# A change to a kernel

A Trainium2 kernel in raw Bass. Each change is traced through the code before it is run; then its result is given, and at the end why.

## The inputs

From the reference program:

~~~python
D_MODEL = 1024
BATCH = 1
SEQ = 512
DEPTH = 1
GRID_W = 64
CTX_LEN = 256
D_MIX = D_MODEL
SSD_WIDTH = D_MIX // 2
SSD_HEADDIM = 64
SSD_HEADS = SSD_WIDTH // SSD_HEADDIM
SSD_GROUPS = 2
HEADS_PER_GROUP = SSD_HEADS // SSD_GROUPS
SSD_STATE = 128
SSD_CONV = 3
SSD_CHUNK = 128
XBC_WIDTH = SSD_WIDTH + 2 * SSD_GROUPS * SSD_STATE
FNET_WIDTH = D_MIX // 4
FNET_GROUPS = 4
FNET_GDIM = FNET_WIDTH // FNET_GROUPS
POOL_WINDOWS = (2, 4, 8, 16)
POOL_WIDTH = D_MIX // 4
POOL_GDIM = POOL_WIDTH // len(POOL_WINDOWS)
D_FF = 256 * ((8 * D_MODEL // 3 + 255) // 256)
FFN_CONV = 3
OFF_Z = 0
OFF_XBC = OFF_Z + SSD_WIDTH
OFF_DT = OFF_XBC + XBC_WIDTH
OFF_FNET = OFF_DT + 2 * SSD_HEADS
OFF_POOL = OFF_FNET + FNET_WIDTH
N_IN = OFF_POOL + POOL_WIDTH
ALPHA = (2.0 * DEPTH) ** 0.25
BETA = (8.0 * DEPTH) ** -0.25
EPS = 1e-6
DEPTH_2 = 2
BLOCK = 128
WINDOW = 128
ROPE_BASE = 10000.0
N_MOD = 6
D_FF_2 = 4 * D_MODEL
A_HEADS = 4
A_HEAD_DIM = D_MODEL // 8
A_GATES = 4 * A_HEADS
def setup_inputs(seed=0):
    out = dict(first_inputs(seed))
    for name, value in second_inputs(seed + 1).items():
        if name != "x":
            out[name + "_2"] = value
    return out
def setup_inputs(seed=0):
    import zlib
    import numpy as np
    out = dict(_drawn_inputs(seed))
    spreads = {}
    factors = {'ctx': 8.0,
     'c_ctx': 8.0,
     'b_ada': 3.841,
     'ssd_conv_b': 8.0,
     'ssd_d': 8.0,
     'ssd_norm_w': 4.563,
     'pool_scale': 7.954,
     'ffn_conv_b': 8.0,
     'norm1_g_2': 3.568,
     'mlstm_norm_g_2': 8.0,
     'swa_q_norm_g_2': 8.0,
     'swa_k_norm_g_2': 8.0,
     'swa_sink_2': 8.0,
     'c_q_norm_g_2': 8.0,
     'c_k_norm_g_2': 8.0}
    for name, (base, spread) in spreads.items():
        noise = np.random.default_rng([zlib.crc32(name.encode()), seed]).standard_normal(out[name].shape)
        drawn = base * np.exp(spread * noise) if base else spread * noise
        out[name] = __import__('jax').numpy.asarray(drawn.astype(out[name].dtype))
    for name, factor in factors.items():
        out[name] = (out[name] * factor).astype(out[name].dtype)
    return out
~~~

## The kernel

This version passes the check below. Parts that the changes do not touch are left out, as marked.

~~~python
from contextlib import ExitStack
from itertools import zip_longest
import math
import numpy as np
import concourse.bass as bass
from concourse import mybir
F32 = mybir.dt.float32
F32R = mybir.dt.float32r
ALU = mybir.AluOpType
ACT = mybir.ActivationFunctionType
AX_X = mybir.AxisListType.X
P = 128
D = 1024
KT = D // P
LAT, CTX = 512, 256
TOK = LAT + CTX
CH = 128
NLAT, NCTX = LAT // CH, CTX // CH
NCH = NLAT + NCTX
# ... lines 20 to 25 left out
SLAB = 256
NS = 4
# ... lines 28 to 69 left out
    for n, head in ((T_CB, 64), (T_CC, 128)):
# ... lines 71 to 85 left out
        self.sem, self.base = sem, 0
    def at(self, n):
        return self.base + n
# ... lines 89 to 92 left out
        self.sem, self.n = sem, 0
# ... lines 94 to 99 left out
def program(nc, w, out):
    ctx = ExitStack()
    with ctx:
# ... lines 103 to 106 left out
        def rounded(name, start, shape):
            return nc.alloc_sbuf_tensor_at(name, shape, F32R, offset=start)
# ... lines 109 to 114 left out
        ring_low = rounded("ring_low", start_of([P, NS, KT, SLAB]), [P, NS, KT, SLAB])
# ... lines 116 to 124 left out
        rows = sb("rows", [P, 64])
# ... lines 126 to 129 left out
        w_halves = sb("w_halves", [P, 3, KT, P], None, F32R)
# ... lines 131 to 133 left out
            return sb("big" + name, [P, 24576], stage)
        hT = sb("hT0", [P, KT, TOK], mixer)
        h_hi = rounded("h_hi0", start_of([P, KT, TOK]), [P, KT, TOK])
        big = own_memory("0")
        big_at = start_of([P, 24576])
# ... lines 139 to 143 left out
        slot_loaded = [ctx.enter_context(nc.semaphore(f"slot_loaded{s}")) for s in range(NS)]
        mm_done = ctx.enter_context(nc.semaphore("mm_done"))
# ... lines 146 to 160 left out
        signals = [0]
        def add_slabs(name, layer, row_groups, col_starts, n_signals):
            first = len(stream)
            for j, c in enumerate(col_starts):
                for r0, kt in row_groups:
                    stream.append((name, layer, r0, kt, c))
                    signals.append(signals[-1] + (n_signals[j] if isinstance(n_signals, list) else n_signals))
            return first
        whole = [(0, KT)]
# ... lines 170 to 183 left out
        for j in range(UP_STEPS):
            for half in range(2):
# ... lines 186 to 189 left out
                if (j, half) in DOWN_AT:
                    g, c = DOWN_AT[j, half]
                    k0, kt = DOWN_GROUPS[g]
                    n = add_slabs("ffn_w_down", 0, [(k0 * P, kt)], [SLAB * c], 2)
                    ffn_units += [("down", n, m, kt, g, c) for m in range(2)]
        for g in (2, 3):
            for c in range(4):
                k0, kt = DOWN_GROUPS[g]
                n = add_slabs("ffn_w_down", 0, [(k0 * P, kt)], [SLAB * c], 2)
                ffn_units += [("down", n, m, kt, g, c) for m in range(2)]
                if g == 2 and c < 2:
                    ffn_units.append(("ada", add_slabs("ada_w_2", 0, whole, [SLAB * ada_turn], 1), ada_turn))
                    ada_turn += 1
        W["up"], W["down_end"] = ffn_units[0][1], len(stream)
        W["ab"] = add_slabs("ab_w_in_2", 0, whole,
                            [0, SLAB, 2 * SLAB, 1024, 3 * SLAB, 1024 + SLAB] + cols_of(AB_O, 2) + cols_of(AB_QB, 2) + [AB_KB],
                            [4] * 3 + [NCH, 4, NCH] + [4] * 5)
        W["ab_out"] = add_slabs("ab_w_out_2", 0, whole, cols_of(0, 4), 4)
        W["mlp_0"], ada_col = len(stream), [0]
# ... lines 209 to 222 stand in the diff
        for q in range(4):
# ... lines 224 to 229 stand in the diff
                return w[name][layer, r0:r0 + kt * P, c:c + SLAB].rearrange("(k p) n -> p k n", p=P)
            m = w[name][layer]
            if d_row:
# ... lines 233 to 236 left out
            return m[:, :, bass.ds(i * d_col + c, SLAB)] if d_col else m[:, :, c:c + SLAB]
        def load_slabs(sp, upto):
            upto = min(upto, len(stream))
            n = issued[0]
# ... lines 241 to 251 stand in the diff
                per_turn = signals[n] - signals[n - NS] if period == NS else signals[n + period] - signals[n]
                reps = 1
                while n + period * (reps + 1) <= upto and all(
                        signals[n + period * reps + s - NS + 1] == signals[n + s - NS + 1] + per_turn * reps and
                        stream[n + period * reps + s] ==
# ... lines 257 to 259 left out
                return reps, steps, per_turn
            while n < upto:
                best = max((NS, 2 * NS, 3 * NS), key=lambda p: (turns_alike(n, p)[0] - 1) * p)
                reps, steps, per_turn = turns_alike(n, best)
                if reps >= 3:
                    with sp.Fori(0, reps) as i:
                        for s in range(best):
                            one(n + s, i, steps[s], per_turn)
# ... lines 268 to 272 left out
        def wait_slab(pe, n, i=None, slabs_per_turn=0):
            v = 16 * (n // NS + 1)
            pe.wait_ge(slot_loaded[n % NS], v if i is None else i * (16 * slabs_per_turn // NS) + v)
        def turns(eng, count, period, body, peel=0):
# ... lines 277 to 288 left out
        def at(i, period, j):
            return j if i is None else i * period + j
# ... lines 291 to 483 left out
        def turn_wait(eng, t, v, i, per_turn):
            eng.wait_ge(t.sem, t.at(v) if i is None else i * per_turn + t.at(v))
        def ada_slab(pe, which, n, a, i=None, slabs=0, per_turn=0):
            wait_slab(pe, n, i, slabs)
            if a - ada_first[0] >= ada_banks[0] or i is not None:
                turn_wait(pe, ADA["ada_rows_out"], a - ada_first[0] - ada_banks[0] + 1, i, per_turn)
# ... lines 490 to 493 left out
            ins.then_inc(mm_done, 1)
        def ada_tiles(pe, a, i=None, per_turn=0):
            turn_wait(pe, ADA["ada_rows_out"], a - ada_first[0] + 1, i, per_turn)
# ... lines 497 to 502 left out
        def ada_take(act, n, a, i=None, per_turn=0, done_per_turn=0):
            v = signals[n] + 1
            act.wait_ge(mm_done, v if i is None else i * done_per_turn + v)
            if a - ada_first[0] >= 2 or i is not None:
                turn_wait(act, ADA["ada_tiles"], a - ada_first[0] - 1, i, per_turn)
# ... lines 508 to 527 left out
        def ada_stage(which, slab0, count, lay, bias_col, gain_cols):
            done[0] = slab0 + count
            ada_first[0] = 0
            with nc.Block() as block:
# ... lines 532 to 535 left out
                def _(pe):
                    def slab(i, j):
                        ada_slab(pe, which, slab0 + j, j, i, NS, NS)
                        if j or i is not None:
                            ada_tiles(pe, j - 1, i, NS)
                    turns(pe, count, NS, slab, 1)
                    ada_tiles(pe, count - 1)
                @block.scalar
                def _(act):
                    turns(act, count, NS, lambda i, j: ada_take(act, slab0 + j, j, i, NS, NS), 1)
# ... lines 546 to 551 left out
            if isinstance(t, int):
                return buf[:, t, t0:t0 + width]
            return buf.rearrange("p t n -> p (t n)")[:, bass.ds(t * n + t0, width)]
        def column_of(buf, c):
# ... lines 556 to 562 stand in the diff
                    jobs_of[n].append((sum(len(x) for x in jobs_of), job))
            n_jobs = sum(len(x) for x in jobs_of)
            H = named("head_sq", "head_var", "head_std", "head_recip", "head_normed")
            temps = [rstd[:, 0:LAT], mean[:, 0:LAT]]
            head_wait = lambda eng, name, v: eng.wait_ge(H[name].sem, H[name].at(v))
            def head_sums(pe, n):
                for u, (src, m, _) in jobs_of[n]:
# ... lines 570 to 572 left out
                    pe.matmul(ps[:, 5 + u % 2, 0:m], head_mat, squares[:, u % 3, 0:m], start=True, stop=True)\
# ... lines 574 to 581 left out
            def head_roots(act, n):
                for u, (src, m, _) in jobs_of[n]:
# ... lines 584 to 586 left out
                    act.activation(temps[u % 2][:, 0:m], ps[:, 5 + u % 2, 0:m], ACT.Sqrt, bias=eps_col,
                                   scale=1.0 / head).then_inc(H["head_std"].sem, 1)
# ... lines 589 to 596 left out
            stride = 3 if ada else 1
            slab_of = lambda n: slab0 + stride * n
            last_unit = lambda u: u + 1 == len(flat) or flat[u + 1][0] != flat[u][0]
            done[0] = slab0 + stride * len(units)
            ada_first[0] = ada[3] if ada else 0
            named("narrow_hi", "narrow_lo", "narrow", "narrow_rows", "narrow_turned", "cleared")
            flat = [(n, x) for n, us in enumerate(units) for x in us]
            h_hi, h_lo = norm.split[0], norm.split[1]
            n_halves = 2 * len(units)
            uses = lambda x: (x[1],) if x[0] == "tile" else (0, 1)
# ... lines 607 to 614 stand in the diff
                if h >= 3:
                    act.wait_ge(mm_done, unit_done(ended[h - 3]))
# ... lines 617 to 630 stand in the diff
                    _, c, _, nt, _, _ = x
                    first = 2 * n % 3
                    w_h = w_halves[:, first:first + 2, k, :]
                    w_l = ring_low[:, slot, k, :]
                    a_h, a_l = h_hi[:, k, c * CH:(c + 1) * CH], h_lo[:, k, c * CH:(c + 1) * CH]
                    terms = ((a_h, w_h), (a_l, w_h), (a_h, w_l))
# ... lines 637 to 640 left out
            assert all(x[0] == "tile" for x in units[0])
            first_of_ctx = min((n for n, x in flat if (x[2] >= LAT if x[0] == "tile" else x[1] >= NLAT)), default=0)
            assert all(signals[slab_of(n) + 1] - signals[slab_of(n)] == len(us) for n, us in enumerate(units))
            with nc.Block() as block:
                @block.sync
                def _(sp):
                    if narrow is not None:
                        sp.dma_start(wnarrow[:, :, :], narrow.rearrange("(k p) n -> p k n", p=P))\
# ... lines 649 to 651 left out
                def _(pe):
# ... lines 653 to 671 left out
                    for r in range(2):
                        mine = [u for u in opening if (flat[u][1][2] >= LAT) == bool(r)]
                        if mine and r == 0:
                            pe.wait_ge(n_lo.sem, n_lo.at(2))
                        for k in range(KT):
                            for u in mine:
# ... lines 678 to 681 left out
                                if k == KT - 1:
                                    ins.then_inc(mm_done, 1)
# ... lines 684 to 686 left out
                    for u, (n, x) in enumerate(flat):
# ... lines 688 to 698 left out
                        pe.wait_ge(n_lo.sem, n_lo.at(2 * n + max(uses(x)) + 1))
                        for k in range(KT):
                            ins = products(pe, n, x, ps[:, u % 4, 0:x[3]], k)
                        ins.then_inc(mm_done, 1)
# ... lines 703 to 709 left out
                        if ada and last_unit(u):
                            for a in (0, 1):
                                ada_slab(pe, ada[0], slab_of(n) + 1 + a, ada[3] + 2 * n + a)
                    if ada:
                        for a in (2 * len(units) - 2, 2 * len(units) - 1):
                            ada_tiles(pe, ada[3] + a)
                @block.vector
                def _(dve):
                    if post is not None:
                        post.dve(dve)
# ... lines 720 to 726 left out
                    if on_dve is not None:
                        on_dve(dve)
                    if ada:
# ... lines 730 to 736 stand in the diff
                        pool.tensor_tensor(narrow_parts[:, :, 16:32], wnarrow[:, :, :],
                                           narrow_parts[:, :, 0:16].bitcast(F32), ALU.subtract)\
                            .then_inc(S["narrow_lo"].sem, 1)
# ... lines 740 to 746 stand in the diff
                    for h in range(min(3, n_halves)):
                        high(act, h)
                    if narrow is not None:
                        act.wait_ge(loaded.sem, loaded.at(16))
                        act.activation(narrow_parts[:, :, 0:16], wnarrow[:, :, :], ACT.Copy)\
                           .then_inc(S["narrow_hi"].sem, 1)
                    if post is not None:
# ... lines 754 to 759 stand in the diff
                        m = u - next(v for v, y in enumerate(flat) if y[0] == n)
                        act.wait_ge(mm_done, signals[slab_of(n)] + m + 1)
                        for h in unit_halves[u]:
                            high(act, h)
# ... lines 764 to 770 stand in the diff
                            act.activation(mean[0:32, 0:LAT], ps[0:32, 4, 0:LAT], ACT.Copy)
                            act.activation(mean[0:32, LAT:TOK], ps[0:32, 5, 256:256 + CTX], ACT.Copy)\
                               .then_inc(S["narrow_rows"].sem, 1)
# ... lines 774 to 777 left out
                        if ada and last_unit(u):
                            for a in (0, 1):
                                ada_take(act, slab_of(n) + 1 + a, ada[3] + 2 * n + a)
            mm_free.close(len(flat))
            norm.close()
            if post is not None:
                post.close()
            for x in H.values():
                x.close(n_jobs)
            if ada:
                ada_close(2 * len(units))
# ... lines 789 to 795 left out
        def val(x, i, per):
            return x if i is None else i * per + x
        def unit_order(n_r, first):
            return [(m, r) for r in range(n_r) for m in range(2)] if first else [(m, r) for m in range(2) for r in range(n_r)]
        def split_stage(w_parts, segments, norm, after=None, w_units=4, after_of={}, until=0, on_sync=None):
# ... lines 801 to 858 left out
            with nc.Block() as block:
# ... lines 860 to 864 left out
                def high(act, x, i, seg, m):
                    if m == 0:
                        wait_slab(act, x["n"], i, seg["ns"])
                    if x["prev"] is not None:
                        v = signals[x["prev"]["n"]] + 1 + max(un["pos"] for un in x["prev"]["units"] if un["m"] == m)
                        act.wait_ge(mm_done, val(v, i, seg["sig"]))
                    act.activation(w_hi[m][:, 0:x["kt"], :], ring[:, x["n"] % NS, 0:x["kt"], m * P:(m + 1) * P],
                                   ACT.Copy).then_inc(SW["w_hi"].sem, 1)
# ... lines 873 to 878 left out
                def takes(eng, name, x, i, seg, m):
                    n_r = len(x["ranges"])
                    for un in x["units"][m * n_r:(m + 1) * n_r]:
                        if x["eng"] == name:
                            v = signals[x["n"]] + un["pos"] + 1
                            eng.wait_ge(mm_done, val(v, i, seg["sig"]))
# ... lines 885 to 887 left out
                def _(pe):
                    norm.pe(pe)
                    def body(s, seg, i):
                        late = []
                        for x in seg["items"]:
# ... lines 893 to 900 left out
                            if x["first"]:
                                for m in range(2):
                                    turn_wait(pe, SW["w_lo"], x["half"] + m + 1, i, seg["halves"])
                                for r, (t0, nt) in enumerate(x["ranges"]):
                                    for k in range(x["kt"]):
                                        x["hooks"]["k"](pe, i, k, r)
                                        h, l = H[:, k0 + k, t0:t0 + nt], L[:, k0 + k, t0:t0 + nt]
                                        for un in x["units"][2 * r:2 * r + 2]:
# ... lines 909 to 912 left out
                                            if k == x["kt"] - 1:
                                                ins.then_inc(mm_done, 1)
                                continue
                            for un in x["units"]:
# ... lines 917 to 931 left out
                                ins.then_inc(mm_done, 1)
# ... lines 933 to 1004 left out
        COL = {}
# ... lines 1006 to 1039 left out
        DT_B, A_ROW, GATE_B, SINK = 0, 16, 32, 48
# ... lines 1041 to 1048 left out
        with nc.Block() as block:
            @block.sync
            def _(sp):
                n_loads = 0
                def load(dst, src):
                    nonlocal n_loads
                    sp.dma_start(dst, src).then_inc(loaded.sem, 16)
# ... lines 1056 to 1089 left out
            def _(act):
                act.wait_ge(loaded.sem, loaded.at(16 * n_small[0]))
                a = rows[:, A_ROW:A_ROW + 16]
# ... lines 1093 to 1098 left out
        with nc.Block() as block:
# ... lines 1100 to 1103 left out
            def _(act):
                act.wait_ge(S["cleared"].sem, S["cleared"].at(1))
                for n, (a, b) in enumerate((("c", "c_ctx"), ("c2", "c_ctx2"))):
                    act.activation(sil[:, n, :, 0], cols[:, COL[a]:COL[a] + 8], ACT.Silu)
                    act.activation(sil[:, n, :, 1], cols[:, COL[b]:COL[b] + 8], ACT.Silu)
        S["cleared"].close(1)
# ... lines 1110 to 1116 stand in the diff
        o += 4 * LAT
        fT = big[:, o:o + 2 * LAT].rearrange("p (t n) -> p t n", t=2)
        o += 2 * LAT
        PP = LAT + 16
        poolT = big[:, o:o + 2 * PP].rearrange("p (t n) -> p t n", t=2)
        o += 2 * PP
        x_tok = big[:, o:o + NCH * 512].rearrange("p (c n) -> p c n", c=NCH)
        o += NCH * 512
        b_tok = big[:, o:o + NCH * 256].rearrange("p (c n) -> p c n", c=NCH)
        o += NCH * 256
# ... lines 1127 to 1134 stand in the diff
            for m in range(2):
                t = 2 * s + m
                us.append(("tile", m, 0, LAT, xbc_pad[:, t, 1:1 + LAT], None))
                if t < 6:
                    us.append(("tile", m, LAT, CTX, xbc_pad[:, t, LP + 1:LP + 1 + CTX], None))
            units.append(sorted(us, key=lambda x: x[2]) if s == 0 else us)
        for s in range(2):
            units.append([("tile", m, 0, LAT, zT[:, 2 * s + m, :], None) for m in range(2)])
        units.append([("tile", m, 0, LAT, fT[:, m, :], None) for m in range(2)])
        units.append([("tile", m, 0, LAT, poolT[:, m, 8:8 + LAT], None) for m in range(2)])
        conv_units = [(t, p0, n, t0) for t in range(N_CONV) for p0, n, t0 in ((0, LAT, 0), (LP, CTX, LAT))
# ... lines 1146 to 1148 left out
        def convolve(dve):
            for s in range(4):
                mine = [(u, x) for u, x in enumerate(conv_units) if x[0] // 2 == s]
                marks = {}
                for tap in range(3):
                    for u, (t, p0, n, t0) in mine:
                        wcol = cols[:, COL["conv_w"] + tap * 8 + t:COL["conv_w"] + tap * 8 + t + 1]
                        src, dst = xbc_pad[:, t, p0 + tap:p0 + tap + n], xbc[:, t, t0:t0 + n]
                        if tap == 0:
                            dve.wait_ge(mm_free.sem, mm_free.at(u + 1))
                            b = cols[:, COL["conv_b"] + t:COL["conv_b"] + t + 1]
# ... lines 1160 to 1165 left out
                        else:
                            ins.then_inc(S["conv_done"].sem, 1)
        def silu_of_conv(act):
            for u, (t, _, n, t0) in enumerate(conv_units):
# ... lines 1170 to 1177 stand in the diff
        dt, dA, t_a, t_b, t_c = (sm(i) for i in range(5))
        named("exp_ln")
        with nc.Block() as block:
            @block.vector
            def _(dve):
# ... lines 1183 to 1196 left out
                a_rows = rows[:, A_ROW:A_ROW + 16].unsqueeze(1).to_broadcast([P, NCH, 16])
# ... lines 1198 to 1206 left out
        tmp = big[:, 0:8 * (LP + CP)]
        Gs = tmp[:, 0:8 * P].rearrange("p (c g n) -> p c g n", c=NLAT, g=2)
        state = tmp[:, 1024:2048].rearrange("p (d g n) -> p d g n", d=2, g=2)
# ... lines 1210 to 1216 stand in the diff
        by_chunk = lambda a: a.rearrange("p (c n) -> p c n", n=16)
        groups = []
        for c in range(NCH):
# ... lines 1220 to 1269 left out
        upto = lambda lst, s: sum(1 for x in lst if x < s)
# ... lines 1271 to 1274 left out
        with nc.Block() as block:
            @block.gpsimd
            def _(pool):
                for s, (d, c, g, k) in enumerate(steps):
                    b = s % 2
                    if s >= 2:
                        if s - 2 in ups:
                            wait(pool, "ds", upto(ups, s - 1))
                        if s - 2 in outs:
                            wait(pool, "y", upto(outs, s - 1))
# ... lines 1285 to 1298 left out
            def _(pe):
# ... lines 1300 to 1310 left out
                for s, (d, c, g, k) in enumerate(steps):
# ... lines 1312 to 1318 left out
                    if s in outs:
# ... lines 1320 to 1324 left out
                        wait(pe, "state", upto(ups, s - 3))
# ... lines 1326 to 1406 left out
        with nc.Block() as block:
# ... lines 1408 to 1412 left out
            def _(sp):
                wait(sp, "zero", 1)
                for a, name in enumerate(("fnet_w", "pool_w")):
                    for g in range(4):
                        h = 64 * (g % 2)
                        sp.dma_start(w4[h:h + 64, 2 * a + g // 2, h:h + 64], w[name][0, g]).then_inc(loaded.sem, 16)
# ... lines 1419 to 1534 left out
        def post_norm(g, b):
            return Norm(True, ONLY_LAT, xT, xT, lambda k, r: cols[:, COL[g] + k:COL[g] + k + 1],
                        lambda k, r: cols[:, COL[b] + k:COL[b] + k + 1], sems=FIRST_NORM)
        def output_projection(name, ranges, more=None, second_ctx=False):
            stage.close()
            with ExitStack() as scope:
# ... lines 1541 to 1548 left out
                def load_ctx(sp):
                    sp.dma_start(ctx_in[:, :, :], w["ctx_2"][0].rearrange("(c p) d -> p c d", p=P)).then_inc(loaded.sem, 16)
# ... lines 1551 to 1558 left out
                def take_ctx(act, lot):
                    for k in ctx_tiles[lot]:
                        act.wait_ge(R["ctx_turned"].sem, R["ctx_turned"].at(k + 1))
                        act.activation(xT[:, k, LAT:TOK], ps[:, 4 + k % 4, 0:CTX], ACT.Copy).then_inc(R["ctx_out"].sem, 1)
                items = []
# ... lines 1564 to 1576 left out
        post = post_norm("ln1_g", "ln1_b")
# ... lines 1578 to 1614 left out
        with nc.Block() as block:
# ... lines 1616 to 1619 left out
            def _(pe):
# ... lines 1621 to 1624 left out
                for k in range(KT):
                    norm.ready(pe, 0, k)
                    for v, (_, n, m, kt, _, _) in enumerate(first):
# ... lines 1628 to 1633 left out
                        if k == KT - 1:
                            ins.then_inc(mm_done, 1)
                for u in ffn_units:
# ... lines 1637 to 1666 left out
                    ins.then_inc(mm_done, 1)
# ... lines 1668 to 1670 left out
            def _(act):
                def high(i):
                    _, n, m, kt = w_units[i][0:4]
                    if m == 0 or i < NW:
                        wait_slab(act, n)
                    act.activation(w_hi[i % NW][:, 0:kt, :], ring[:, n % NS, 0:kt, m * P:(m + 1) * P],
                                   ACT.Copy).then_inc(SW["w_hi"].sem, 1)
# ... lines 1678 to 1681 left out
                for u in ffn_units:
# ... lines 1683 to 1686 left out
                    act.wait_ge(mm_done, end_of(u))
# ... lines 1688 to 1704 left out
                    if j is not None:
                        for m in range(2):
                            t = 2 * j + m
                            wait(act, "prod", t + 1)
                            if t >= SLOTS:
                                act.wait_ge(mm_done, group_end[t // 6 - 2])
# ... lines 1711 to 1739 left out
            def _(dve):
# ... lines 1741 to 1746 left out
                for u in w_units:
                    if u[0] == "down":
                        dve.wait_ge(mm_done, end_of(u))
# ... lines 1750 to 1788 left out
        big = own_memory("1")
        big_at = start_of([P, 24576])
        post = post_norm("ln2_g", "ln2_b")
        def mlp_stage(layer, ranges):
            with ExitStack() as scope:
# ... lines 1794 to 1799 left out
                mlp(layer, ranges, norm, h_parts, m_parts, w_parts)
        def mlp(layer, ranges, norm, h_parts, m_parts, w_parts):
# ... lines 1802 to 1805 left out
            first = W[f"mlp_{layer}"]
# ... lines 1807 to 1810 left out
            def hidden(q, j, last_w2):
# ... lines 1812 to 1814 left out
                    if u >= 4:
                        turn_wait(nc.scalar, R["m_lo"], u - 3, i, per_q)
                    return nc.scalar.activation(relus[u % 4][:, 0:ranges[r][1]], bank, ACT.Relu)
# ... lines 1818 to 1824 stand in the diff
                        u = q * per_q + j * n_u + pos
                        sq = relus[u % 4][:, 0:nt]
                        turn_wait(dve, mm_free, u + 1, i, per_q)
                        dve.tensor_tensor(sq, sq, sq, ALU.mult).then_inc(v_order.sem, 1)
                        dve.wait_ge(v_order.sem, val(v_at + u + 1, i, per_q))
                        dve.tensor_copy(m_hi[:, 2 * j + tile, t0:t0 + nt], sq).then_inc(R["m_hi"].sem, 1)
                def low(pool, i, m):
                    for pos in range(m * n_r, (m + 1) * n_r):
# ... lines 1833 to 1836 left out
                        pool.tensor_tensor(m_lo[:, 2 * j + tile, t0:t0 + nt], relus[u % 4][:, 0:nt],
                                           m_hi[:, 2 * j + tile, t0:t0 + nt].bitcast(F32), ALU.subtract)\
                            .then_inc(R["m_lo"].sem, 1)
                hooks = {"dve_half": high, "pool_half": low}
# ... lines 1841 to 1851 left out
            segments, n, ada_no = [], first, 0
            for q in range(4):
                items, last_w2 = [], n
                for j in range(4):
                    take, hooks = hidden(q, j, last_w2)
# ... lines 1857 to 1872 stand in the diff
            if layer == 0:
                after = lambda dve: ada_finish(dve, 2, 0, 24, COL["b_ada2_1"], (COL["norm1_1"], COL["norm2_1"]))
            v_order.n += 4 * per_q
# ... lines 1876 to 1878 left out
            if layer == 0:
                ada_close(24)
        def head_norms(jobs, load=None):
# ... lines 1882 to 1884 left out
            with nc.Block() as block:
                @block.sync
                def _(sp):
                    if load is not None:
                        load(sp)
# ... lines 1890 to 1943 left out
        def attention(jobs, scale, bufs, side=()):
# ... lines 1945 to 1948 left out
            flat = ps[:, :, :].rearrange("p b n -> p (b n)")
            n_jobs = len(jobs)
            with nc.Block() as block:
# ... lines 1952 to 1956 left out
                def _(pe):
# ... lines 1958 to 1967 left out
                    def turn(j):
                        width = jobs[j][2]
                        wait(pe, "norm", j + 1)
                        if j >= 1:
                            wait(pe, "turned_out", j)
                        for c in range(width // P):
                            ins = pe.transpose(flat[:, 2048 + c * P:2048 + (c + 1) * P],
                                               sc[:, j % 2, c * P:(c + 1) * P], ident)
                        sig(ins, "turned")
# ... lines 1977 to 1983 left out
                            ins = pe.matmul(ps[p0:p0 + d, 6 + j % 2, 0:P], v[c], pt[:, j % 2, c * P:(c + 1) * P],
                                            start=(c == 0), stop=(c == width // P - 1))
                        sig(ins, "pv")
# ... lines 1987 to 1995 stand in the diff
                @block.vector
                def _(dve):
                    def top(j):
# ... lines 1999 to 2002 left out
                        sig(dve.tensor_reduce(t, flat[:, b * 1024:b * 1024 + width], AX_X, ALU.max), "top")
# ... lines 2004 to 2059 left out
        def band_attention(qb, kb, vb, out_t, sc, pt, bands, tops, nsink, dens, side):
# ... lines 2061 to 2084 left out
            flat = ps[:, :, :].rearrange("p b n -> p (b n)")
# ... lines 2086 to 2090 left out
            with nc.Block() as block:
# ... lines 2092 to 2099 left out
                def _(pe):
# ... lines 2101 to 2120 left out
                    def turn(p):
                        for e in range(2):
                            wait(pe, "norm", 2 * p + e + 1)
                            if p >= 1:
                                wait(pe, ("turned_a", "turned_v")[e], p)
                            for c in range(len(blocks(pairs[p][1])[0])):
                                ins = pe.transpose(flat[:, T_AT[e] + c * P:T_AT[e] + (c + 1) * P],
                                                   sc[:, p % 2, e, 1 + c * P:1 + (c + 1) * P], ident)
                            sig(ins, "turned")
# ... lines 2130 to 2233 left out
        used = [0]
# ... lines 2235 to 2246 left out
        units = []
# ... lines 2248 to 2260 left out
        head_jobs = [[] for _ in range(8)] + \
# ... lines 2262 to 2329 left out
        used[0] = free0
# ... lines 2331 to 2345 left out
        with nc.Block() as block:
# ... lines 2347 to 2388 left out
                sig(dve.tensor_copy(dens[0][0:4, 0:1], m_in[:, 0, 0:1]), "rows")
# ... lines 2390 to 2394 left out
            def _(pe):
                wait(pe, "rows", 1)
# ... lines 2397 to 2594 left out
        def load_tables(sp):
            sp.dma_start(rope_tabs, w["const_tables"][T_CB:T_CB + 2].rearrange("t p n -> p t n"))\
              .then_inc(loaded.sem, 16)
            sp.wait_ge(loaded.sem, loaded.at(16))
# ... lines 2599 to 2626 left out
        big = own_memory("2")
        big_at = start_of([P, 24576])
        cur[0] = 2
        used[0] = 0
# ... lines 2631 to 2639 left out
        units = [[("tile", m, 0, LAT, qc[:, 2 * s + m, :], None) for m in range(2)] for s in range(4)]
        units.append([("tile", m, t0, nt, kc[:, m, t0:t0 + nt], None) for m in range(2) for t0, nt in BOTH])
        units.append([("rows", c, 0, SLAB, vc[:, c, :], None) for c in range(NCH)])
        with nc.Block() as block:
            @block.sync
            def _(sp):
                sp.dma_start(tabs, w["const_tables"][T_CC:T_CC + 2].rearrange("t p n -> p t n"))\
                  .then_inc(loaded.sem, 16)
                sp.wait_ge(loaded.sem, loaded.at(16))
        loaded.close(16)
        head_jobs = [[(qc[:, 2 * s + m, :], LAT, cols[:, COL["c_q_norm"]:COL["c_q_norm"] + 1]) for m in range(2)]
# ... lines 2651 to 2653 left out
        units_stage(W["c"], units, modulated(0, False, xT, None, BOTH, (h_hi, c_lo, c_where)), None, None,
                    head_jobs=head_jobs, head_mat=ones)
# ... lines 2656 to 2671 left out
        with nc.Block() as block:
# ... lines 2673 to 2682 left out
            def _(sp):
                for c in range(NLAT):
                    sp.wait_ge(tr_free_v.sem, tr_free_v.at(c + 1))
                    sp.wait_ge(tr_free_a.sem, tr_free_a.at(c + 1))
                    sp.dma_start(out[0, c * CH:(c + 1) * CH, :], y_out[:, c, :]).then_inc(stored.sem, 16)
                sp.wait_ge(stored.sem, stored.at(16 * NLAT))
# ... lines 2689 to 2709 left out
~~~

## The check

Each version is built for the chip and then run in the instruction-level simulator with its race detector on. The run must end, and the outputs must be finite and agree with the reference within bounds. A version can fail by a data race, a semaphore race, a deadlock, NaN or inf, wrong values, a read of memory that it has not written, or a refusal by the build. The simulator fills memory that was never written with NaN and refuses most reads of bytes that still belong to an earlier tile.

## Change 1, to the kernel above

~~~diff
--- before.py
+++ after.py
@@ -209,14 +209,13 @@
         for q in range(4):
             for j in range(4):
                 add_slabs("mlp_w1_2", 0, whole, [1024 * q + SLAB * j], 4)
-                for _ in range(1 if q else (2, 2, 2, 3)[j]):
+                add_slabs("ada_w_2", 1, whole, [ada_col[0]], 1)
+                ada_col[0] += SLAB
+            for j in range(4):
+                if q in (1, 2):
                     add_slabs("ada_w_2", 1, whole, [ada_col[0]], 1)
                     ada_col[0] += SLAB
-            for j in range(4):
                 add_slabs("mlp_w2_2", 0, [(1024 * q, KT)], [SLAB * j], 4)
-                if q == 0 and j < 3:
-                    add_slabs("ada_w_2", 1, whole, [ada_col[0]], 1)
-                    ada_col[0] += SLAB
         W["c"] = add_slabs("c_w_in_2", 0, whole, cols_of(0, 6), [2] * 4 + [4, NCH])
         W["c_out"] = add_slabs("c_w_out_2", 0, whole, cols_of(0, 4), 2)
         W["mlp_1"] = len(stream)
@@ -224,6 +223,7 @@
             add_slabs("mlp_w1_2", 1, whole, cols_of(1024 * q, 4), 2)
             add_slabs("mlp_w2_2", 1, [(1024 * q, KT)], cols_of(0, 4), 2)
         issued = [0]
+        split_off = {}
         def slab_source(entry, i=None, d_row=0, d_col=0):
             name, layer, r0, kt, c = entry
             if i is None:
@@ -241,11 +241,14 @@
             def one(n, i=None, step=(0, 0), per_turn=0):
                 if n >= NS:
                     used = signals[n - NS + 1]
-                    sp.wait_ge(mm_done, used if i is None else i * per_turn + used)
+                    if n - NS in split_off:
+                        sp.wait_ge(*split_off[n - NS])
+                    else:
+                        sp.wait_ge(mm_done, used if i is None else i * per_turn + used)
                 sp.dma_start(ring[:, n % NS, 0:stream[n][3], :], slab_source(stream[n], i, *step))\
                   .then_inc(slot_loaded[n % NS], 16)
             def turns_alike(n, period):
-                if n < NS or n + 2 * period > upto:
+                if n < NS or n + 2 * period > upto or split_off:
                     return 1, None, 0
                 steps = [(stream[n + period + s][2] - stream[n + s][2], stream[n + period + s][4] - stream[n + s][4])
                          for s in range(period)]
@@ -556,7 +559,7 @@
             return buf[:, c:c + 1] if isinstance(c, int) else buf[:, bass.ds(c, 1)]
         SW = named("w_hi", "w_lo")
         def units_stage(slab0, units, norm, narrow, bias_rows, cleared=(), ada=None,
-                        on_dve=None, on_act=None, head_jobs=(), head_mat=None, head=P, post=None):
+                        on_dve=None, on_act=None, head_jobs=(), head_mat=None, head=P, post=None, w_low=None):
             jobs_of = [[] for _ in units]
             for n, js in enumerate(head_jobs):
                 for job in js:
@@ -607,8 +610,13 @@
             ended = [max(u for u, (n, x) in enumerate(flat) if n == h // 2 and h % 2 in uses(x)) for h in range(n_halves)]
             unit_done = lambda u: signals[slab_of(flat[u][0])] + u - next(v for v, y in enumerate(flat) if y[0] == flat[u][0]) + 1
             ring_half = lambda h: ring[:, slab_of(h // 2) % NS, :, (h % 2) * P:(h % 2 + 1) * P]
+            low_half = lambda h: (w_low[:, h % 2, :, :] if w_low is not None else
+                                  ring_low[:, slab_of(h // 2) % NS, :, (h % 2) * P:(h % 2 + 1) * P])
             n_hi, n_lo = SW["w_hi"], SW["w_lo"]
-            assert all(2 * n % 3 != 2 for n, us in enumerate(units) if us[0][0] == "rows")
+            assert all(2 * n % 3 != 2 and w_low is None for n, us in enumerate(units) if us[0][0] == "rows")
+            split_off.clear()
+            if w_low is not None:
+                split_off.update({slab_of(n): (n_lo.sem, n_lo.at(2 * n + 2)) for n in range(len(units))})
             def high(act, h):
                 if h % 2 == 0:
                     wait_slab(act, slab_of(h // 2))
@@ -617,14 +625,16 @@
                 act.activation(w_halves[:, h % 3, :, :], ring_half(h), ACT.Copy).then_inc(n_hi.sem, 1)
             def low(pool, h):
                 pool.wait_ge(n_hi.sem, n_hi.at(h + 1))
-                pool.tensor_tensor(ring_low[:, slab_of(h // 2) % NS, :, (h % 2) * P:(h % 2 + 1) * P], ring_half(h), w_halves[:, h % 3, :, :].bitcast(F32),
-                                   ALU.subtract).then_inc(n_lo.sem, 1)
+                if w_low is not None and h >= 2:
+                    pool.wait_ge(mm_done, unit_done(ended[h - 2]))
+                pool.tensor_tensor(low_half(h), ring_half(h), w_halves[:, h % 3, :, :].bitcast(F32), ALU.subtract)\
+                    .then_inc(n_lo.sem, 1)
             def products(pe, n, x, out, k):
                 slot = slab_of(n) % NS
                 if x[0] == "tile":
                     _, m, t0, nt, _, _ = x
                     w_h = w_halves[:, (2 * n + m) % 3, k, :]
-                    w_l = ring_low[:, slot, k, m * P:(m + 1) * P]
+                    w_l = low_half(2 * n + m)[:, k, :]
                     a_h, a_l = h_hi[:, k, t0:t0 + nt], h_lo[:, k, t0:t0 + nt]
                     terms = ((w_h, a_h), (w_h, a_l), (w_l, a_h))
                 else:
@@ -730,7 +740,8 @@
                         ada_finish(dve, ada[1], ada[3], ada[3] + 2 * len(units), ada[2], None)
                 @block.gpsimd
                 def _(pool):
-                    for h in range(min(3, n_halves)):
+                    ahead = 3 if w_low is None else 2
+                    for h in range(ahead):
                         low(pool, h)
                     if narrow is not None:
                         pool.wait_ge(S["narrow_hi"].sem, S["narrow_hi"].at(1))
@@ -740,7 +751,7 @@
                     for view, value in cleared:
                         pool.memset(view, value).then_inc(S["cleared"].sem, 1)
                     norm.pool(pool)
-                    for h in range(3, n_halves):
+                    for h in range(ahead, n_halves):
                         low(pool, h)
                 @block.scalar
                 def _(act):
@@ -754,6 +765,13 @@
                         post.act(act)
                     norm.act(act)
                     unit_halves = [[h + 3 for h in range(n_halves - 3) if ended[h] == u] for u in range(len(flat))]
+                    after_unit = [[] for _ in flat]
+                    if w_low is not None:
+                        unit_halves = [[] for _ in flat]
+                        after_unit[ended[0]].append(3)
+                        for h in range(4, n_halves):
+                            n = h // 2 - 1
+                            after_unit[next(u for u, y in enumerate(flat) if y[0] == n) if h % 2 == 0 else ended[2 * n]].append(h)
                     if cleared:
                         act.wait_ge(S["cleared"].sem, S["cleared"].at(len(cleared)))
                     for u, (n, x) in enumerate(flat):
@@ -764,7 +782,9 @@
                         act.activation(x[4], ps[:, u % 4, 0:x[3]] if len(x[4].shape) == 2 else
                                        ps[:, u % 4, 0:x[3]].rearrange("p (h d) -> p h d", d=x[4].shape[2]),
                                        ACT.Copy, scale=x[5] or 1.0).then_inc(mm_free.sem, 1)
-                        if on_act is not None and n_halves - 1 in unit_halves[u]:
+                        for h in after_unit[u]:
+                            high(act, h)
+                        if on_act is not None and n_halves - 1 in unit_halves[u] + after_unit[u]:
                             on_act(act)
                         if u == len(units[0]) - 1 and narrow is not None:
                             act.wait_ge(S["narrow"].sem, S["narrow"].at(1))
@@ -1110,7 +1130,7 @@
         ada_stage(0, W["ada"], 8, 0, COL["b_ada"], None)
         LP, CP = LAT + 2, CTX + 2
         xbc_pad = big[:, 0:8 * (LP + CP)].rearrange("p (t n) -> p t n", t=8)
-        o = 8 * (LP + CP)
+        o = 8 * ((8 * LP + 7 * CP + 7) // 8)
         xbc = big[:, o:o + 8 * TOK].rearrange("p (t n) -> p t n", t=8)
         o += 8 * TOK
         zT = big[:, o:o + 4 * LAT].rearrange("p (t n) -> p t n", t=4)
@@ -1127,8 +1147,10 @@
         yT = big[:, o:o + 4 * LAT].rearrange("p (t n) -> p t n", t=4)
         o += 4 * LAT
         assert o <= 24576
-        low_at = o - 4 * LAT - NCH * 768
+        after_y, low_at = o, o - 4 * LAT - NCH * 768
         in_lo = rounded("in_lo", big_at + 4 * low_at, [P, KT, TOK])
+        assert low_at + KT * TOK + 2 * D <= 24576
+        in_w_low = rounded("in_w_low", big_at + 4 * (low_at + KT * TOK), [P, 2, KT, P])
         units = []
         for s in range(4):
             us = []
@@ -1170,8 +1192,8 @@
                 act.wait_ge(S["conv_done"].sem, S["conv_done"].at(u + 1))
                 act.activation(xbc[:, t, t0:t0 + n], xbc[:, t, t0:t0 + n], ACT.Silu)
         units_stage(W["in"], units, modulated(0, True, xT, None, BOTH, (h_hi, in_lo, xbc)), w["w_in"][0, :, OFF_DT:OFF_DT + 16],
-                    rows[:, DT_B:DT_B + 16], [(xbc_pad, 0.0), (poolT, 0.0)], (0, 0, COL["b_ada"], 8),
-                    convolve, silu_of_conv)
+                    rows[:, DT_B:DT_B + 16], [(xbc_pad[:, 0:7, :], 0.0), (xbc_pad[:, 7, 0:LP], 0.0), (poolT, 0.0)],
+                    (0, 0, COL["b_ada"], 8), convolve, silu_of_conv, w_low=in_w_low)
         S["conv_done"].close(len(conv_units))
         n16 = NCH * 16
         sm = lambda i: small[:, i * n16:(i + 1) * n16]
@@ -1210,7 +1232,7 @@
         xd = tmp[:, 2048:3072].rearrange("p (b k n) -> p b k n", b=2, k=2)
         seg = tmp[:, 3072:4096].rearrange("p (b h n) -> p b h n", b=2, h=4)
         lmat = tmp[:, 4096:5120].rearrange("p (b h n) -> p b h n", b=2, h=4)
-        e_row = tmp[:, 5120:6144].rearrange("p (b h n) -> p b h n", b=2, h=4)
+        e_row = big[:, after_y:after_y + 1024].rearrange("p (b h n) -> p b h n", b=2, h=4)
         c_dec = squares[:, 0:2, :].rearrange("p b (h n) -> p b h n", h=4)
         g_mask = mean[:, 0:256].rearrange("p (b n) -> p b n", b=2)
         neg_cs, e_tot, decay = t_a, t_b, t_c
@@ -1818,7 +1840,7 @@
                 def high(dve, i, m):
                     if q and j == 0 and m == 0:
                         v = signals[last_w2]
-                        dve.wait_ge(mm_done, val(v, i, signals[last_w2] - signals[last_w2 - (8 if layer else 12)]))
+                        dve.wait_ge(mm_done, val(v, i, signals[last_w2 + 8 + 8 * (1 - layer)] - signals[last_w2] if q < 3 else 0))
                     for pos in range(m * n_r, (m + 1) * n_r):
                         tile, r = order_[pos]
                         t0, nt = ranges[r]
@@ -1857,16 +1879,15 @@
                     items.append(("w", n, KT, (h_hi, h_lo, 0), ranges, "act", take, hooks))
                     n += 1
                     if layer == 0:
-                        k = 1 if q else (2, 2, 2, 3)[j]
-                        items += [("ada", n + x, 1, ada_no + x) for x in range(k)]
-                        n, ada_no = n + k, ada_no + k
+                        items.append(("ada", n, 1, ada_no))
+                        n, ada_no = n + 1, ada_no + 1
                 for j in range(4):
                     take, hooks = back(q, j)
+                    if layer == 0 and q in (1, 2):
+                        items.append(("ada", n, 1, ada_no))
+                        n, ada_no = n + 1, ada_no + 1
                     items.append(("w", n, KT, (m_hi, m_lo, 0), ranges, "dve", take, hooks))
                     n += 1
-                    if layer == 0 and q == 0 and j < 3:
-                        items.append(("ada", n, 1, ada_no))
-                        n, ada_no = n + 1, ada_no + 1
                 segments.append((items, 1))
             segments = [segments[0], (segments[1][0], 2), segments[3]]
             after = None
@@ -1987,9 +2008,9 @@
                     scores(0)
                     scores(1)
                     for j in range(n_jobs):
-                        turn(j)
                         if j + 2 < n_jobs:
                             scores(j + 2)
+                        turn(j)
                         if j >= 1:
                             values(j - 1)
                     values(n_jobs - 1)
~~~

### Trace

1. The hunks in order.
 a. `mlp_0` slab stream: each q now has w1, ada, w1, ada, and so on; q 1 and 2 put an ada slab before each w2.
 b. `split_off = {}` is added beside `issued`.
 c. `one` may wait on `split_off[n - NS]` instead of `mm_done`; `turns_alike` gives no loop while `split_off` is non-empty.
 d. `units_stage` gains `w_low`; `low_half`, `split_off` filling, `low`, `products`, Pool's `ahead` and ScalarE's `after_unit` follow it.
 e. `xbc_pad` keeps its view, but `o` shrinks, so `xbc` overlaps its tail.
 f. `in_w_low` is placed in `big` after `in_lo`; the memset of `xbc_pad` is split in two views.
 g. `e_row` moves to `big[:, after_y:after_y + 1024]`.
 h. The `high` wait in `mlp` has a new per-turn stride.
 i. The `items` of `mlp` follow the stream.
 j. `attention` issues `scores(j + 2)` before `turn(j)`.

2. Stream against items. Ada slabs: q0 has 4, q1 has 4+4, q2 has 8, q3 has 4, total 24. `ada_finish(dve, 2, 0, 24, ...)` and `ada_close(24)` expect 24. Columns 0..23 times 256 = 6144 = N_MOD*1024. In the items, w1 then ada; before each w2 an ada when `q in (1, 2)`. The stream uses the same order. Slabs per q are 12, 16, 16, 12: 56. The old counts were 4+9+4+3 = 20 for q0, and 12 for the others, also 56. So `W["c"]` keeps its position modulo NS.

3. Looped segment: `segments[1]` with 2 turns covers q1 and q2, each 16 slabs, a multiple of NS = 4 as `16 * slabs_per_turn // NS` needs. Signals per turn: 4*4 + 8 + 4*4 = 40, equal in q1 and q2. Are references to the previous turn the same for q1 and q2? `last_w2` is n at the start of the q, used as `signals[last_w2]`: all products of the earlier q. For q1, that is signals after q0. Stride: `signals[last_w2 + 8 + 8 * (1 - layer)] - signals[last_w2]` for q < 3: layer 0 gives last_w2+16, which is 40; layer 1 gives last_w2+8, the 8 slabs of a q. Correct. For q = 3, `i` is None in the last segment, so stride 0 is unused by `val`. The hidden closure is built per q from items of segment 1, q = 1, so q < 3 holds. Closed.

4. Does the `x["prev"]` relation differ between q1's first turn and its second? In q1 the previous slab with w halves is q0's last w2, directly before n; in q2 it is q1's last w2, also directly before. Its signal value is `signals[n_prev] + 1 + max pos` over the units of the same m: for m = 1, in q1 signals[first+11]+4, in q2 signals[first+27]+4, difference signals[first+28] less signals[first+12] = 40. Consistent.
 The ada waits: `turn_wait(pe, ADA["ada_rows_out"], a - ada_first[0] - ada_banks[0] + 1, i, per_turn)`. q1's a runs 4..11, per turn 8, q3 at 20..23. The per_turn for ada is computed in left-out lines; the earlier segment had 4 per turn. Whether it is derived from the items is not printed. `ada_tiles` placement in split_stage is left out too.

5. Ring loads for that stage: the sync side uses `turns_alike`, whose period choice is `(NS, 2 * NS, 3 * NS)`. With period 16 not offered, do loops of shorter period appear wrongly? The equality test compares stream and signals, so a match is verified; otherwise single issues. In q1 the w1/ada interleave has period 2 within period 4: slabs n..n+3 = w1, ada, w1, ada with step columns 512; then reps is at most 2 in the first 8, followed by ada, w2, which differ by name. `if reps >= 3` fails; plain issue. For period 4 and the `d_row`/`d_col` steps nothing new occurs. Only code size changes. Closed by `stream[n + period * reps + s] ==`.

6. `split_off` at the sync engine. It is filled in `units_stage` before the Block, so loads in that stage see it; `slab_of(n) = W["in"] + 3n`, giving `(n_lo.sem, n_lo.at(2n + 2))`. The slot of slab 3n is released once both low halves are written, each of which waits `n_hi.at(h + 1)`, so ScalarE's read of the ring precedes it. Does PE still read the ring slot? `products` reads `w_halves`, `low_half` (now `in_w_low`) and `h` parts; `ring_low` uses the "rows" branch, which the assert forbids with `w_low`. So nothing else reads the slot. What if the wait exceeds what the Pool has produced while loads are blocked in order? That is the deadlock question, step 8.
 Are there later loads when `n - NS in split_off` after `units_stage` is over? `split_off.clear()` runs only at the next `units_stage`. None should be left: the keys end at W["in"] + 21 and this stage issues past W["in"] + 25; one with n-NS in the dict would wait on `n_lo` at an absolute count. `n_lo.at` adds base, evaluated when filled, and semaphore values are only rising, so the wait holds later. In stages between, `split_off` non-empty only disables loops in `turns_alike`: more unrolled instructions through `ffn` and out stages.
 Yet are the looped stages consistent? `turns_alike` returns `1, None, 0`, and `best = max(...)` picks NS with value 0; `reps` 1 goes to the left-out else branch. Previously that same return existed for `n < NS`, so that branch accepts it.

7. Is the semaphore `n_lo` shared with a cleared or reset base? `close` is left out; `at` uses `base + n`, so base advances. If the semaphore were cleared the passing code's absolute `mm_done` style would not fit; nothing printed clears it.

8. Schedule of the "in" stage. Units count: 4 xbc, 2 z, f, pool = 8, n_halves 16, ada 16 slabs, stream of 24 slabs with stride 3. Unit flat: s0 has 4 units sorted (m0 LAT, m1 LAT, m0 CTX, m1 CTX), s1, s2: (m0 LAT, m0 CTX, m1 LAT, m1 CTX); s3: t = 6, 7 not < 6, so 2 units; then 2 each. flat = 12 + 2 + 4 + 4 = 22. flat indices: n0 0-3, n1 4-7, n2 8-11, n3 12-13, n4 14-15, n5 16-17, n6 18-19, n7 20-21.
 ended: h0 = 2, h1 = 3, h2 = 5, h3 = 7, h4 = 9, h5 = 11, h6 = 12, h7 = 13, and so on, h15 = 21.
 `after_unit`: `after_unit[ended[0]=2].append(3)`. h = 4: n = 1, even, first unit of n1 = 4. h = 5: n = 1, odd, `ended[2 * 1]` = ended[2] = 5. h = 6: n = 2, unit 8. h = 7: ended[4] = 9. h = 8: n = 3, unit 12; h = 9: ended[6] = 12. h = 14: n = 6, unit 18; h = 15: ended[12] = 18. All 3..15 appear once and in order within unit 12: 8 then 9.

9. `high(h)` waits `mm_done >= unit_done(ended[h - 3])`, being after ScalarE has drained unit u. For h = 3: unit_done(2). Fine. h = 4: ended[1] = 3, at unit 4: passed. h = 5: ended[2] = 5 at unit 5. h = 6: ended[3] = 7 at 8. h = 7: ended[4] = 9 at 9. h = 8: ended[5] = 11 at 12. h = 9: ended[6] = 12 at 12. h = 15: ended[12] = 18 at 18. None waits for a PE unit that ScalarE itself must still free, as each has already been drained.
 `high` for even h also waits for the slab: h = 4 needs slab_of(2) = base+6. Its load waits the slot of slab base+2, an ada slab, by mm_done at signals[base+3]. That ada is done by PE after n0's last unit 3: `ada_slab` for slab 1 and 2 follows the opening. Then unit 4 follows, so at ScalarE after unit 4 it is loaded eventually. h = 6: slab base+9, slot of base+5 (ada of n1), done after unit 7; at ScalarE after unit 8. Good. h = 8: slab base+12, slot of base+8, ada of n2, done after 11. Good.

10. Loads in order on sync: base+4 needs slab base+0's n_lo 2 (halves 0, 1 at the start). base+7 needs slab base+3 (n = 1): n_lo.at(4), i.e. low(3). low(3) waits `mm_done >= unit_done(ended[1]=3)` and n_hi 4, from high(3) after unit 2. base+7 (ada of n2) is needed at the ending of n2. base+6 comes earlier. base+10 needs base+6 (n = 2): low(5), after high(5) at unit 5 and PE unit ended[3] = 7. base+10 is n3's ada. Fine. base+16 needs base+12 (n = 4): low(9), after high(9) at unit 12 and unit ended[7] = 13. base+15 (n = 5) needs base+11, ada of n3, done after 13. All forward.
 Does PE wait for weights that come too late? PE unit u of n waits `n_lo.at(2 * n + max(uses) + 1)`. Unit 4 (n1, m0): n_lo 3 = low(2): high(2) is in the first three of `range(min(3, n_halves))`, low(2) waits unit_done(ended[0] = 2). Pool runs `ahead` = 2, then memsets, `norm.pool`, then low(2). Unit 6: low(3), high(3) after drain of unit 2. Unit 8 (n2 m0): low(4): high(4) after drain of unit 4; PE unit ended[2] = 5. Good. Unit 12 (n3 m0): low(6): high(6) after drain of unit 8, PE 9. Good. Unit 13: low(7): high(7) after 9, low waits ended[5] = 11. Good. Unit 14: low(8), high(8) after 12, ended[6] = 12. Unit 20: low(14), high(14) after 18, ended[12] = 18. No cycle.

11. The opening phase. The opening reads units of n0 and `n_lo.at(2)` for r = 0. The printed opening is `flat[u][1][2] >= LAT` split over the units before some bound; `assert all(x[0] == "tile" for x in units[0])`. With Pool's low(2) now after `norm.pool`, does norm.pool depend on PE past the opening? Old low(2) was before it, and Pool ran low(3) after it; PE opening of n0 needs norm.pool but not low(2). Safe. high(2) at ScalarE start waits only slab base+3, loaded into slot 3 without w_low dependence. Is base+3's load waiting on base-1? That is not in `split_off`.

12. `low` and ScalarE's overwrite of `w_halves[h % 3]`: high(3) overwrites slot 0 read by low(0) and PE h0. high(3) waits unit_done(ended[0]), and PE's unit 2 waited for n_lo 2. Is the same true generally, low(h-3) before high(h)? PE unit of h-3 waited n_lo.at(h-2). Closed. `low(h)` overwriting `in_w_low[h % 2]` read by PE for h-2: the added `mm_done` wait for unit_done(ended[h - 2]). Are mm_done values ordered with PE? Matmuls complete in program order, as the Trainium skill says of TensorE, so a count is a prefix. But is unit_done in completion order with the opening? The opening completes r = 0 (units 0, 1) then r = 1 (2, 3): sorted the same. Closed.

13. Memory: sizes of `big`. LP = 514, CP = 258; 8*(772) = 6176. New o = 8*((4112 + 1806 + 7)//8) = 8*(5925//8 = 740) = 5920. 8*LP + 7*CP = 4112 + 1806 = 5918. But `xbc_pad` is laid out as t-major [8, 772]: t = 7 starts at 5404, its LAT part ends 5404+514 = 5918. The CTX part of t = 7 is 5918..6175, and overlaps `xbc` from 5920. Is it used? Units: `if t < 6` writes the CTX part. t = 7 has no CTX. conv_units: `for p0, n, t0 in ((0, LAT, 0), (LP, CTX, LAT))` with a condition left out. t = 6, 7 are C; presumably the condition excludes CTX for t >= 6. N_CONV is not printed. The memset skips `xbc_pad[:, 7, LP:]`, so a read of it would not find zeros; t = 6's CTX is still cleared. If t >= 6 CTX conv existed, mm_free.at(u + 1) indexing by conv units would have to match flat units of n3, which has two; `dve.wait_ge(mm_free.sem, mm_free.at(u + 1))` over conv_units index u matches flat 0..13 only if the condition is excluded. So 14 conv units; closed by that index.

14. Offsets: xbc 5920, +6144 = 12064 zT; +2048 = 14112; fT shown after `o += 4 * LAT`: fT at 14112, +1024 = 15136 poolT; PP = 528, +1056 = 16192 x_tok; +3072 = 19264 b_tok; +1536 = 20800 yT; +2048 = 22848 = after_y. low_at = 22848 - 2048 - 6*768 = 22848 - 2048 - 4608 = 16192. That is x_tok's start. in_lo takes 8*768 = 6144: 16192..22336. in_w_low: [P, 2, 8, 128] = 2048: 22336..24384. Assert: 22336 + 2048 = 24384 <= 24576. Fits. e_row: 22848..23872 <= 24576. Fits; it overlaps in_w_low, dead after the stage, and x_tok/b_tok/yT are written later behind a Block end. Who reads e_row first? Its writes are in the SSD stage, as with the old place; shape 1024 = b2 × h4 × 128, same.

15. Why was e_row moved: tmp 5120:6144 would now overlap xbc from 5920. The view `tmp = big[:, 0:8 * (LP + CP)]` = 0..6175 now overlaps xbc at 5920..6175. Other `tmp` slices or `big` users in the left-out lines are not visible; printed ones all end below 5120.
 Does anything else sit in 23872 or 22848..24575 at SSD or FNET time? Later stages such as the pool/fnet scratch with left-out definitions may; the code formerly asserted only `o <= 24576`, with o at 23104. Buffers in the tail are unseen.

16. DVE conv writes and memset races: the xbc region 5920..6175 is xbc t=0's first 256 columns. The memset views end at 5918 for t = 7, so no clear hits `xbc`. But `modulated(..., (h_hi, in_lo, xbc))` uses `xbc` as scratch during norm, with Pool's memset first: previously disjoint, and still disjoint now. The memset `xbc_pad[:, 0:7, :]` covers 0..5403 and `xbc_pad[:, 7, 0:LP]` 2-D. poolT memset at 15136..16191, in_lo from 16192: disjoint. `cleared` has 3 views; the ScalarE wait is `len(cleared)`. The close of "cleared" in units_stage: left out, may use len. Each view is 2-D or 3-D of f32 for Pool in SBUF, legal. Does a dependent wait elsewhere use a fixed 2? DVE convolve waits mm_free, after ScalarE waited cleared. Closed.

17. `in_w_low` is F32R in an address shared with `big`; writes are Pool `tensor_tensor` with output dtype F32R, as with `ring_low`, and `low_half(h)` is [P, KT, P], matching `ring_half`. `products` uses `low_half(...)[:, k, :]` [P, 128]. Does anything in the earlier stage still use that `big` region? The Block boundary precedes. In the "in" stage, on_dve/on_act touch xbc_pad and xbc only, ada's temporaries unseen.

18. ScalarE's `on_act` condition: n_halves - 1 = 15 in `after_unit[18]`: silu_of_conv runs after unit 18's drain instead of the earlier place. It waits conv_done by DVE, which waits mm_free up to 14; drained. Previously, 15 was in unit ended[12] = 18 also. PE banks `u % 4` for 19.. wait mm_free, while ScalarE is in silu, fine. But at u = 18 `high` was before the drain; now after. Ada takes follow later: `if ada and last_unit(u)`, unaffected.

19. `for h in range(ahead)` dropped `min(3, n_halves)`: other stages have n_halves >= 3 (6 units in "c", 11 in "ab"). Closed. In `after_unit` with no `w_low` all lists are empty.

20. The attention reorder. PE: scores(0), scores(1), then scores(j+2) before turn(j). scores(j + 2) presumably writes bank pair `(j % 2) * 1024`, and must wait that scores j are consumed. `top(j)` reads `flat[:, b * 1024:...]`; b = j % 2, banks 0..3; turn uses 2048.. (banks 4, 5), values banks 6, 7. The wait in scores(j + 2) is on the consumer of scores j: the top or the exp that reads PSUM into sc; turn(j) waits "norm" j + 1, which follows these. So scores(j + 2) waits for something no later than norm(j), which does not depend on turn(j). Could it depend on PE through buffers? The softmax write to `sc[:, j % 2]` needs turned j-2, issued already. For j, sc slot j % 2 needs turn(j - 2), which ran before. So no cycle. But scores' own wait lines, 1959 to 1966, are left out: if scores(j + 2) leaned on the wait of turn(j) (`norm` j + 1) for its bank, it would race after the move. The printed lines do not settle that.

21. Bias of mm_done for split slots: units' mm_done unchanged. One more check: `high(h)` for even h reading a ring slot: load base+4 overwrites slot 0 after n_lo 2, ahead of PE's use of h0: PE reads no ring. ada slab at slot 0 (base+4) is read by `ada_slab` itself. Closed. The wait on `n_lo` by sync is of monotone Pool increments, in order per the Pool stream; the cores complete by instruction, and the semaphore fires on completion.

22. Weighing. No printed line breaks. The riskiest new access is PE's read of `in_w_low[h % 2]` while Pool refills it, closed by `pool.wait_ge(mm_done, unit_done(ended[h - 2]))`. Next are `e_row` at `after_y`, which fits by 704 elements, and the unseen waits of `scores` and the ada per-turn count. The forecast is a pass, with a data race as the main remaining risk.

Verdict before the run: it passes the check (chance of passing: 72 in 100).

### Result

The version passed the check. It also gave the right result on a Trainium2 chip.

## Why change 1 passed

A near version deadlocked:

~~~text
DeadlockException: Deadlock detected!
simulate(): machine quiescent with 64 timeline(s) still parked — deadlock:
  core 0 I-1560: parked on SemWait { wait: SyncWait { sync_type: semaphore, id: 158, ant_name: Some("narrow_turned"), wait_mode: sem_ge_imm, wait_value: Some(1), wait_reg: None }, receive_overhead_ns: 7 }
  core 0 I-1658: parked on SemWait { wait: SyncWait { sync_type: semaphore, id: 104, ant_name: Some("mm_done"), wait_mode: sem_ge_imm, wait_value: Some(11), wait_reg: None }, receive_overhead_ns: 35 }
[cut]
~~~

From that version to this one:

~~~diff
--- before.py
+++ after.py
@@ -741,5 +741,6 @@
                 @block.gpsimd
                 def _(pool):
-                    for h in range(min(3, n_halves)):
+                    ahead = 3 if w_low is None else 2
+                    for h in range(ahead):
                         low(pool, h)
                     if narrow is not None:
@@ -751,5 +752,5 @@
                         pool.memset(view, value).then_inc(S["cleared"].sem, 1)
                     norm.pool(pool)
-                    for h in range(3, n_halves):
+                    for h in range(ahead, n_halves):
                         low(pool, h)
                 @block.scalar
@@ -1147,5 +1148,5 @@
         o += 4 * LAT
         assert o <= 24576
-        low_at = o - 4 * LAT - NCH * 768
+        after_y, low_at = o, o - 4 * LAT - NCH * 768
         in_lo = rounded("in_lo", big_at + 4 * low_at, [P, KT, TOK])
         assert low_at + KT * TOK + 2 * D <= 24576
@@ -1232,5 +1233,5 @@
         seg = tmp[:, 3072:4096].rearrange("p (b h n) -> p b h n", b=2, h=4)
         lmat = tmp[:, 4096:5120].rearrange("p (b h n) -> p b h n", b=2, h=4)
-        e_row = tmp[:, 5120:6144].rearrange("p (b h n) -> p b h n", b=2, h=4)
+        e_row = big[:, after_y:after_y + 1024].rearrange("p (b h n) -> p b h n", b=2, h=4)
         c_dec = squares[:, 0:2, :].rearrange("p b (h n) -> p b h n", h=4)
         g_mask = mean[:, 0:256].rearrange("p (b n) -> p b n", b=2)
~~~

`low(2)` is the place most easily broken. With `w_low` set, the code makes it refill the half used by `low(0)`, so it waits `mm_done` at `unit_done(ended[0])`. Here `ended[0]` is 2; taking the eight single-signal slabs of `ada_stage(0, W["ada"], 8, ...)` as the only earlier signals, the value is 8 + 3 = 11.

Unit 2 should belong to the PE opening, whose list is not printed. Its products read `h_hi` and `h_lo`, the split that the norm produces, and Pool's share of the norm is `norm.pool(pool)`, whose body is left out. Pool executes its queue in order. In the near version `for h in range(min(3, n_halves))` put `low(2)`, with its wait, ahead of both the `narrow_parts` subtraction and `norm.pool(pool)`. Pool then waited for a product that needed Pool's own later work.

The message fits: I-1658 is parked on `mm_done` at 11, the value `low(2)` waits for, while ScalarE's own waits for 11 stand behind its wait on `cleared`, which Pool had not yet signalled; the wait on `narrow_turned` at 1 is likely starved downstream by the missing `narrow_lo`. The message names no engine.

`ahead = 3 if w_low is None else 2` leaves `low(2)` until after `norm.pool(pool)`, and by then the opening can finish. Without `w_low` the extra wait is absent, so three halves ahead stay safe, as in the kernel before the change.

The near version's `e_row` at `tmp[:, 5120:6144]` would also overlap `xbc` from 5920; that run deadlocked first, so this was not run.

The trace in hindsight. Step 11 decided it, together with step 10: `low(2)` now follows `norm.pool`, and the opening "needs norm.pool but not low(2)". It did not spell out that the older Pool order would hang, and step 22 ranked the refill of `in_w_low` higher. One clause is false: step 18 says that `silu_of_conv` runs after unit 18's drain "instead of the earlier place", but `on_act(act)` already stood after that drain before the change; only the `high` calls moved behind it. Nothing in the forecast rests on that. The recount agrees on 22 units, `low_at` 16192, `in_w_low` ending at 24384 and 40 signals per turn.

Step 4 (the ada per-turn count), step 13 (the `conv_units` condition), step 15 (other users of `tmp` and the tail) and step 20 (the waits in `scores`) rested on left-out lines. The pass answers them for the simulator; the chip run gave the right result too. Step 15's reason for moving `e_row` is sound.

To carry over. When a buffer gets fewer slots and its writer gains a wait on the reader, check that no work the reader needs stands behind that wait on the writer's own in-order queue, above all among the writes issued ahead.
